# A change to a kernel

A Trainium2 kernel in raw Bass. Each change is traced through the code before it is run; then its result is given, and at the end why.

## The inputs

From the reference program:

~~~python
D_MODEL = 1024
BATCH = 1
SEQ = 256
DEPTH = 2
CTX_LEN = 256
GRID_W = 64
MLA_HEADS = 8
MLA_NOPE = 64
MLA_ROPE = 32
MLA_V = 64
MLA_QK = MLA_NOPE + MLA_ROPE
Q_LORA = 768
KV_LORA = 256
NA_HEADS = 8
NA_DIM = 64
NA_KH = 8
NA_KW = 16
D_FF = 4 * D_MODEL
N_BRANCH = 2
ROPE_BASE = 10000.0
ROPE_PAIRS = MLA_ROPE // 4
EPS = 1e-6
Q_BLOCK = 128
OFF_CQ = N_BRANCH * D_MODEL
OFF_CKV = OFF_CQ + Q_LORA
OFF_KR = OFF_CKV + KV_LORA
OFF_NA = OFF_KR + MLA_ROPE
IN_COLS = OFF_NA + 3 * NA_HEADS * NA_DIM
N_MEM = 256
GROUP_WIDTH = 512
D_MIX = 4 * GROUP_WIDTH
NORM_EPS = 1e-6
RET_HEADS = 4
RET_HEAD_DIM = 128
RET_CHUNK = 128
SSD_HEADS = 8
SSD_HEAD_DIM = 64
SSD_GROUPS = 2
SSD_STATE = 128
SSD_CONV = 4
SSD_CHUNK = 128
SSD_BC = SSD_GROUPS * SSD_STATE
SSD_CONV_DIM = GROUP_WIDTH + 2 * SSD_BC
SSD_NORM_GROUP = GROUP_WIDTH // SSD_GROUPS
DT_MIN = 1e-3
DT_MAX = 1e-1
A_INIT_MIN = 1.0
A_INIT_MAX = 16.0
SB_HEADS = 4
SB_HEAD_DIM = 128
SB_BLOCK = 128
MEM_HEADS = 4
MEM_HEAD_DIM = 128
def setup_inputs(seed=0):
    out = dict(first_inputs(seed))
    for name, value in second_inputs(seed + 1).items():
        if name != "x":
            out[name + "_2"] = value
    return out
def setup_inputs(seed=0):
    import zlib
    import numpy as np
    out = dict(_drawn_inputs(seed))
    spreads = {}
    factors = {'g_qa': 8.0,
     'g_mla_q': 8.0,
     'g_mla_k': 8.0,
     'g_na_q': 8.0,
     'g_na_k': 8.0,
     'rpb': 8.0,
     'pre_norm_g_2': 2.781,
     'post_norm_g_2': 4.782,
     'conv_b_2': 4.294,
     'd_skip_2': 200.0,
     'ssd_norm_g_2': 18.338,
     'mem_norm_g_2': 8.0}
    for name, (base, spread) in spreads.items():
        noise = np.random.default_rng([zlib.crc32(name.encode()), seed]).standard_normal(out[name].shape)
        drawn = base * np.exp(spread * noise) if base else spread * noise
        out[name] = jnp.asarray(drawn.astype(out[name].dtype))
    for name, factor in factors.items():
        out[name] = (out[name] * factor).astype(out[name].dtype)
    return out
~~~

## The kernel

This version passes the check below. Parts that the changes do not touch are left out, as marked.

~~~python
from contextlib import ExitStack
import numpy as np
import concourse.bass as bass
from concourse import mybir
F32 = mybir.dt.float32
ALU = mybir.AluOpType
ACT = mybir.ActivationFunctionType
AXX = mybir.AxisListType.X
P = 128
D, L, T, TC = 1024, 2, 256, 256
KT = D // P
TT = T + TC
# ... lines 13 to 34 left out
FIRST = 8
# ... lines 36 to 41 left out
GROUP = 3
# ... lines 43 to 196 left out
    at, out = 0, {}
# ... lines 198 to 201 left out
PARAMS, NPARAMS = columns([
# ... lines 203 to 205 left out
CONST, NCONST = columns([("ident", P), ("ones", P), ("eps", 1), ("one", 1), ("pair", P), ("rot", P), ("half", 2),
# ... lines 207 to 210 left out
def program(nc, dram, numbers):
    chunks, place = weight_chunks()
    ctx = ExitStack()
    with ctx:
# ... lines 215 to 228 left out
        def event(name, *key):
            assert not numbers or (name, *key) in numbers, (name, *key)
            return sem(name), numbers.get((name, *key), 1)
        def buffers(ring_name, items):
            rings[ring_name], freed[ring_name] = items, [None] * len(items)
        def take(eng, ring_name, key, until, among=None):
# ... lines 235 to 266 left out
        par = sb("par", [P, NPARAMS])
        con = sb("con", [P, NCONST])
# ... lines 269 to 300 left out
        h_hi1 = part("h_hi1", [P, KT, TT], yT_at)
        h_lo1 = part("h_lo1", [P, KT, TT], h_at)
# ... lines 303 to 343 left out
        def p(name, l=None):
            a, b = PARAMS[name]
            n = (b - a) // L if l is not None else b - a
            return par[:, a + (l or 0) * n:a + (l or 0) * n + n]
        def mod(l, s):
            return mod_ctx[:, l, :] if s else p("b_ada", l)
        def c(name):
            return con[:, CONST[name][0]:CONST[name][1]]
        ident, ones, pair, eps, one = c("ident"), c("ones"), c("pair"), c("eps"), c("one")
        cq = lowrank[:, 0:3072].rearrange("p (k t) -> p k t", k=6)
# ... lines 354 to 364 left out
        ada = wide[:, 0:16384].rearrange("p (j k c) -> p j k c", j=FIRST, k=KT)
# ... lines 366 to 372 left out
        heads1 = {"mq": mq, "mk": mk, "nq": nq, "nk": nk, "cq": cq, "ckv": ckv}
# ... lines 374 to 377 left out
        at = 2048 + 2 * HALF
# ... lines 379 to 425 left out
        def copied_by(name, l):
            return "copied1" if l and name in ("cq", "nq") else "copied"
# ... lines 428 to 431 left out
        def split_turn(l, i):
            out = []
            for c in range(1, 5):
                key = ("g1", l, 2 * c) if c < 4 else ("g2", l, 0)
                for a in range(2):
                    turn_of = FILL_FROM[l] + 2 * FILL_STEPS[l] * (c - 1) + 2 - l + a
                    if i == min(turn_of, 16 * len(groups(l)) - 1):
                        out.append((place[key][0], a))
# ... lines 440 to 442 left out
        def groups(l):
# ... lines 444 to 446 left out
            if l == 0:
                out.append(("mlac", mq, mk, mv, mla, 0, 2, 0))
                out.append(("nac", nq, nk, nv, na, 0, 2, 4))
            out.append(("na", nq, nk, nv, na, TC, 4, 4))
# ... lines 451 to 453 left out
        def _(pe):
            used = {"chunk": -1, "open": set()}
            def next_bank(*key, until, among=None):
                return take(pe, "bank", key, until, among)
# ... lines 458 to 465 left out
            def split_weights(key):
                i, off, nk, w = place[key]
                piece = (i, half_of(key)) if slots[i][0] == 1 else (i,)
                if piece != used["chunk"]:
                    used["chunk"] = piece
                    pe.wait_ge(*event("w_lo", *piece))
                used["open"].add(piece)
                if slots[i][0] == 3:
                    both = rounded(i), small_lo[:, slots[i][1], :]
                else:
                    both = [w_parts[slots[i][3]][:, a, :] for a in range(2)]
                return [v[:, off:off + nk * w].rearrange("p (k w) -> p k w", k=nk) for v in both]
            def split_product(ps, w, k, hi, lo, nk):
                pe.matmul(ps, w[0][:, k, :], hi, start=k == 0, stop=False)
                pe.matmul(ps, w[0][:, k, :], lo, start=False, stop=False)
                return pe.matmul(ps, w[1][:, k, :], hi, start=False, stop=k == nk - 1)
            def split_linear(ps, key, hi, lo, ready):
                w = split_weights(key)
                nk = place[key][2]
                for k in range(nk):
                    if ready:
                        pe.wait_ge(*event(*ready, k))
                    mm = split_product(ps, w, k, hi[:, k, :], lo[:, k, :], nk)
# ... lines 489 to 500 left out
            def linear(out, w, src, ready=None, first=True, last=True):
                nk = w.shape[1]
                for k in range(nk):
                    if ready:
                        pe.wait_ge(*event(*ready, k))
                    mm = pe.matmul(out, w[:, k, :], src(k), start=first and k == 0, stop=last and k == nk - 1)
                return mm
            def sum_squares(name, l, n, w, stationary=ones, among=None, idle=0):
                ps = next_bank("ss", name, l, until=("rs_log", name, l), among=among)
                idle_products(ps, w, idle)
                if n > 2:
                    pe.wait_ge(*event("square_used", name, l, n - 3))
                for k in range(max(0, n - 2), n):
                    if k == n - 1 or n <= 2:
                        pe.wait_ge(*event("squared", name, l, k))
# ... lines 516 to 524 stand in the diff
                pe.matmul(ps[:, 0:T], ones, given("sq", (name, l, KT - 2))[:, cut[a]], start=True, stop=False)
                pe.wait_ge(*event("squared", name, l, KT - 1, a))
                mm = pe.matmul(ps[:, 0:T], ones, given("sq", (name, l, KT - 1))[:, cut[a]], start=False, stop=True)
                mm.then_inc(*signal("psum_full", "ss", name, l, a))
            def half_tile(done, n, a, hi, lo, *key):
                ps = next_bank(*key, n, a, until=(done, *key[1:], n, a))
# ... lines 531 to 548 left out
            def rotate(key, rows, src, until, among=None):
                ps = next_bank(*key, until=until, among=among)
                mm = pe.matmul(ps[rows, 0:T], c("rot")[rows, rows], src, start=True, stop=True)
                full(mm, *key)
            def nv_tile(l, i, t):
                ps = next_bank("nv", l, i, t, until=("v_copied", "nv", l, i, t))
                for a in range(2):
                    w = split_weights(("nv", l, i, a))
                    for k in range(4):
                        hi, lo = (v[:, 4 * a + k, P * t:P * t + P] for v in (h_hi1, h_lo1))
# ... lines 559 to 562 left out
            def split_values(name, l, lw, i):
                banks = [next_bank(name, l, i, t, until=("v_copied", name, l, i, t)) for t in range(2)]
                for a in range(2):
                    w = split_weights((name, lw, i, a))
                    for t in range(2):
                        for k in range(4):
                            hi, lo = (v[:, 4 * a + k, P * t:P * t + P] for v in (h2_hi, h2_lo))
                            pe.matmul(banks[t][:, 0:256], hi, w[0][:, k, :], start=4 * a + k == 0, stop=False)
                            pe.matmul(banks[t][:, 0:256], hi, w[1][:, k, :], start=False, stop=False)
                            mm = pe.matmul(banks[t][:, 0:256], lo, w[0][:, k, :], start=False, stop=4 * a + k == KT - 1)
# ... lines 573 to 576 left out
            def softmax_attention(tiles, per, between=None, beyond=None, fill=None):
                open_pair = []
                turn_banks = TURN_BANKS if per == 4 else LATE_BANKS[lw]
                def values_behind(j):
# ... lines 581 to 587 left out
                    if u % 4 == 3:
                        ps = next_bank(tiles[j][0], "Y", u // 4, until=("y_copied", tiles[j][0], u // 4), among=VALUE_BANKS)
                        value_pair(tiles[j], j // 4, ps, 0)
                        open_pair.append((tiles[j], j // 4, ps))
# ... lines 592 to 619 left out
                full(value(ps, u // 2), g, "Y", u // 2)
            def value_pair(tile, unit, ps, half):
                g, u, nk, _, value = tile
                if half == 0:
                    pe.wait_ge(*event("probT", g, u))
# ... lines 625 to 633 stand in the diff
                                   start=k < STRIPS, stop=k >= KT - STRIPS)
                mm.then_inc(*signal("psum_full", "ada", l, j))
            def turn_modulation(l, j):
                ps = next_bank("adaT", l, j, until=("mod", l, j))
                row = given("tmp", ("ada", l, j))
                pe.wait_ge(*event("ada_copied", l, j))
                for i in range(2):
                    mm = pe.matmul(ps[:, 2 * i:2 * i + 2], row[:, P * i:P * i + P], strip_sum[:, 0:2], start=True, stop=True)
                mm.then_inc(*signal("psum_full", "adaT", l, j))
            def first_norm():
                for n in range(4):
                    ps = next_bank("c_row", n, until=("c_row", n))
                    pe.wait_ge(*event("c_diag", n))
                    full(pe.matmul(ps[:, :], ones, c_diag[:, 512 * n:512 * n + 512], start=True, stop=True), "c_row", n)
                pe.wait_ge(*event("silu_strip"))
                modulation(0, 4)
# ... lines 650 to 655 stand in the diff
                    mm.then_inc(*signal("square_summed", "n1", 0, k))
                turn_modulation(0, 5)
                pe.wait_ge(*event("square_used", "n1", 0, 5))
# ... lines 659 to 667 stand in the diff
            for l in range(L):
                t0 = q0(l)
                cw = TT - t0
                if l == 0:
                    pe.wait_ge(*event("silu_c"))
                    first_norm()
                banks = [next_bank("cq", l, i, until=(copied_by("cq", l), "cq", l, i)) for i in range(GROUP)]
                group_w = [split_weights(("cq", l, i)) for i in range(GROUP)]
                for k in range(KT):
# ... lines 677 to 693 stand in the diff
                def project(name, i, c0):
                    ps = next_bank(name, l, i, until=(copied_by(name, l), name, l, i))
                    full(split_linear(ps[:, 0:TT - c0], (name, l, i), h_hi1[:, :, c0:TT], h_lo1[:, :, c0:TT], None),
                         name, l, i)
                def project_heads(name, c0, behind=None):
# ... lines 699 to 705 left out
                def project_keys(behind=None):
# ... lines 707 to 713 left out
                    full(split_linear(ps[0:QK, :], ("kr", l), h_hi1, h_lo1, None), "kr", l, 0)
                for i in range(GROUP, 6):
                    project("cq", i, t0)
                if l == 0:
                    project_keys()
                    sum_squares("cq", l, 6, cw)
                    sum_squares("ckv", l, 2, TT)
                    project_heads("nq", t0)
                else:
                    project_heads("nq", t0, lambda: sum_squares("cq", l, 6, cw))
                    project_keys(lambda: head_sum("nq", 3, l, cw))
# ... lines 725 to 746 left out
                def query_sum(i):
                    ps = next_bank("ss", ("mq", i), l, until=("rs_log", ("mq", i), l), among=QUERY_BANKS)
                    pe.wait_ge(*event("q_added", l, i))
                    mm = pe.matmul(ps[:, 0:cw], pair, given("sq", (("mq", i), l, 0))[:, 0:cw], start=True, stop=True)
                    full(mm, "ss", ("mq", i), l)
                for i in range(6):
# ... lines 753 to 756 left out
                    for k in range(6):
                        if i == 0:
                            pe.wait_ge(*event("cq_lo", l, k))
                        mm = split_product(ps[:, 0:cw], w, k, cq_hi[k][:, t0:TT], cq_lo[:, k, t0:TT], 6)
# ... lines 761 to 793 left out
                gate_hi = h_hi1[:, :, t0:TT]
                b_hi, b_lo = b_high[l][:, :, t0:TT], b_parts[:, 1, :, t0:TT]
                def turn_tile(name, n, hi, lo, by, ready=None):
                    ps = next_bank(name, l, n, until=(by, name, l, n))
                    full(split_linear(ps[:, 0:cw], (name, l, n), hi, lo, ready if n == 0 else None), name, l, n)
                gate_bank = [None]
                def gate_step(i):
# ... lines 801 to 807 left out
                    for k in range(at * step, at * step + at):
                        if n == 0:
                            pe.wait_ge(*event("h_lo", "h", l, k))
                        mm = split_product(gate_bank[0][:, 0:cw], w, k, gate_hi[:, k, :], h_lo[:, k, :], KT)
# ... lines 812 to 818 left out
                banks = [next_bank("out", l, n, until=("x_attn", l, n)) for n in range(2)]
                weight = [split_weights(("out", l, n)) for n in range(2)]
                for k in range(KT):
                    pe.wait_ge(*event("b_lo", "yg", l, k))
                    last = [split_product(banks[n][:, 0:cw], weight[n], k, yg_hi[l][:, k, t0:TT], yg_lo[:, k, t0:TT], KT)
                            for n in range(2)]
                full(last[0], "out", l, 0, more=True)
                full(last[1], "out", l, 1)
                for n in range(2, KT if l else KT - 2):
                    ps = next_bank("out", l, n, until=("x_attn", l, n))
                    full(split_linear(ps[:, 0:cw], ("out", l, n), yg_hi[l][:, :, t0:TT], yg_lo[:, :, t0:TT], None), "out", l, n)
                if l:
                    sum_squares("n2", l, KT, cw, idle=3)
                else:
                    closing_tiles("x_attn", "n2", l, yg_hi[l], yg_lo, "out", l)
                for g in range(NG):
                    if g == 0:
                        banks = [next_bank("ff1", l, n, until=("relu", l, n)) for n in range(2)]
                        weight = [split_weights(("ff1", l, n)) for n in range(2)]
                        if l:
                            idle_products(banks[0], 0, 7)
                            for k in range(KT):
                                pe.wait_ge(*event("h_lo", "n2", l, k))
                                last = [split_product(banks[n][:, 0:cw], weight[n], k, h_hi[:, k, :], h_lo[:, k, :], KT)
                                        for n in range(2)]
                        else:
                            for a in range(2):
                                for k in range(KT):
# ... lines 847 to 849 left out
                                    last = [split_product(banks[n][:, cut[a]], weight[n], k, h_hi[:, k, cut[a]], h_lo[:, k, cut[a]], KT)
                                            for n in range(2)]
                        full(last[0], "ff1", l, 0, more=True)
                        full(last[1], "ff1", l, 1)
                    for n in range(GT * g + (0 if g else 2), GT * g + GT):
                        ps = next_bank("ff1", l, n, until=("relu", l, n))
                        full(split_linear(ps[:, 0:cw], ("ff1", l, n), h_hi, h_lo, None), "ff1", l, n)
# ... lines 857 to 859 left out
                    for n in range(KT - 2 if closing else KT):
                        ps = next_bank("ff2", l, g, n, until=("x_mlp", l, g, n))
                        full(split_linear(ps[:, 0:cw], ("ff2", l, g, n), b_hi, b_lo,
# ... lines 863 to 881 left out
            for lw in range(L):
# ... lines 883 to 901 left out
                banks = [next_bank(name, l, i, until=freed_by(name, l, i)) for name, i in PROJ2[0:2]]
                pair_w = [split_weights((name, lw, i)) for name, i in PROJ2[0:2]]
                for k in range(KT):
                    pe.wait_ge(*event("h2_lo", l, k))
                    last = [split_product(banks[a][:, 0:T], pair_w[a], k, h2_hi[:, k, :], h2_lo[:, k, :], KT) for a in range(2)]
                full(last[0], PROJ2[0][0], l, PROJ2[0][1], more=True)
                full(last[1], PROJ2[1][0], l, PROJ2[1][1])
# ... lines 909 to 943 left out
                def ssd_product(j):
# ... lines 945 to 948 left out
                    for k, (out, src) in enumerate(((slice(0, T), slice(0, T)), (slice(P, T), slice(T, W2)))):
                        for i in range(2):
                            hd = 2 * j + i
                            mm = pe.matmul(ps[64 * i:64 * i + 64, out], vals2["xs"][:, k, 64 * hd:64 * hd + 64],
                                           given("ssd_e", ("ssd_g", l, hd))[:, src], start=k == 0, stop=k == 1)
# ... lines 954 to 1068 left out
                def output_rows(banks, c, a):
                    w = split_weights(("out2", lw, c, a))
                    for t in range(2):
                        for i in range(2):
# ... lines 1073 to 1076 left out
                            pe.matmul(banks[t][:, :], hi, w[0][:, i, :], start=k == 0, stop=False)
                            pe.matmul(banks[t][:, :], hi, w[1][:, i, :], start=False, stop=False)
                            mm = pe.matmul(banks[t][:, :], lo, w[0][:, i, :], start=False, stop=k == 15)
# ... lines 1080 to 1092 left out
                if lw + 1 == L:
                    for j in range(1, 16):
                        if j in (1, 8):
                            banks = row_banks(1) if j == 8 else [bank(("out2", l, 0, t)) for t in range(2)]
                        output_rows(banks, j // 8, j % 8)
# ... lines 1098 to 1113 left out
        def _(sp):
            sp.dma_start(par[:, :], dram["par"]).then_inc(*signal("par_in", by=16))
            sp.dma_start(con[:, 0:NFIRST], dram["con"][:, 0:NFIRST]).then_inc(*signal("con_in", by=16))
            def first_chunk(j, after=None):
                if after is not None:
                    sp.wait_ge(*event(f"{'ada' if after in COLUMN_CHUNKS else 'rows'}_in{after}", after))
                name = f"ada_in{j}" if j in COLUMN_CHUNKS else f"rows_in{j}"
                sp.dma_start(ada[:, j, :, :], dram["ada"][j]).then_inc(*signal(name, j, by=16))
            def first_x(a, after):
                sp.wait_ge(*event(f"{'ada' if after in COLUMN_CHUNKS else 'rows'}_in{after}", after))
# ... lines 1124 to 1126 left out
            def weight_chunk(i):
                size = chunks[i][1]
                kd, slot, old, _, _ = slots[i]
                for j in old:
                    if slots[j][0] == 1:
                        sp.wait_ge(*event("w_lo", j, 1))
                    else:
                        sp.wait_ge(*event(*chunk_used(j)))
                to = small if kd > 1 else ring
                sp.dma_start(to[:, slot, 0:size], dram["w"][at[0]:at[0] + P * size].rearrange("(p s) -> p s", p=P)).then_inc(*signal(loaded(i), i, by=16))
                at[0] += P * size
            first_chunk(4)
            first_chunk(6)
            first_chunk(5)
# ... lines 1141 to 1149 stand in the diff
            sp.dma_start(con[:, NFIRST:], dram["con"][:, NFIRST:]).then_inc(*signal("con_rest_in", by=16))
            for i in range(GROUP, len(chunks)):
                weight_chunk(i)
            for t in range(2):
                for a in range(2):
# ... lines 1155 to 1183 left out
        def _(act):
# ... lines 1185 to 1190 left out
            def square(name, l, k, n, src):
# ... lines 1192 to 1195 left out
                act.activation(s[:, 0:src.shape[-1]], src, ACT.Square).then_inc(*signal("squared", name, l, k))
# ... lines 1197 to 1221 left out
            def modulation(l, j):
                row = take(act, "tmp", ("ada", l, j), ("psum_full", "adaT", l, j))
                act.wait_ge(*event("psum_full", "ada", l, j))
                act.activation(row[:, 0:256], bank(("ada", l, j))[:, 0:256], ACT.Copy).then_inc(*signal("ada_copied", l, j))
# ... lines 1226 to 1229 left out
            def softmax(tiles, per, between=None, spare=None):
                for i in range(len(tiles) + AHEAD):
                    if i >= AHEAD:
# ... lines 1233 to 1235 left out
                        if behind >= 0:
                            last, u, _ = tiles[behind]
                            act.wait_ge(*event("psum_full", last, "Y", u // per))
# ... lines 1239 to 1269 left out
            def split_weights(key, ahead=2, later=0):
                pieces, end = splits_until(split_next["at"], key, ahead, later)
                for i, a in pieces:
                    if slots[i][0] == 1:
                        split_half(i, a)
                        continue
                    _, slot, _, _, before = slots[i]
                    size = chunks[i][1]
                    act.wait_ge(*event(loaded(i), i))
                    for j in before:
                        for used in [chunk_used(j)] if slots[j][0] == 3 else [chunk_used(j, 0), chunk_used(j, 1)]:
                            act.wait_ge(*event(*used))
                    act.activation(rounded(i)[:, 0:size], small[:, slot, 0:size], ACT.Copy).then_inc(*signal("w_hi", i))
                split_next["at"] = max(split_next["at"], end)
# ... lines 1284 to 1287 left out
            for l in range(L):
                l_now[0] = l
                t0 = q0(l)
                cw = TT - t0
                def high_n2(k, a):
# ... lines 1293 to 1295 left out
                    act.activation(h_hi2[l][:, k, cut[a]], given("raw", ("n2", l, k, a))[:, cut[a]], ACT.Identity,
                                   bias=mod(l, a)[:, 24 + k:25 + k]).then_inc(*signal("h_hi", "n2", l, k, a))
                def norm2():
                    rms("n2", l, D, P, cw, ("scaled", "n2", l, KT - 1))
                    for k in range(KT):
# ... lines 1301 to 1304 left out
                        for s in ((1, 0) if t0 == 0 else (0,)):
                            cols = slice((1 - s) * TC, (1 - s) * TC + TC)
                            ins = act.activation(h_hi2[l][:, k, cols], r[:, cols], ACT.Identity,
                                                 bias=mod(l, s)[:, 24 + k:25 + k])
                        ins.then_inc(*signal("h_hi", "n2", l, k))
                if l == 0:
# ... lines 1311 to 1313 left out
                    modulation(0, 4)
                    modulation(0, 5)
                    act.wait_ge(*event("x_in0"))
                    for k in range(4):
                        first_square(k)
# ... lines 1319 to 1329 stand in the diff
                        square("n1", l, k, KT, x[:, k, :])
                    split_weights(("cq", l, 3), 1)
                def high_h(j):
                    k, _, both = streams(l)[j]
                    if l and j < KT:
                        act.wait_ge(*event("scaled", "n1", l, j))
                        act.activation(h_hi1[:, k, cut[0]], given("raw", ("n1", l, k))[:, cut[0]], ACT.Identity,
                                       bias=mod(l, 0)[:, k:k + 1]).then_inc(*signal("h_hi", "n1", l, j))
                        return
                    act.wait_ge(*event("scaled", "n1", l, j))
                    for s in both:
                        cols = slice((1 - s) * TC, (1 - s) * TC + TC)
                        ins = act.activation(h_hi1[:, k, cols], h[:, k, cols], ACT.Identity, bias=mod(l, s)[:, k:k + 1])
# ... lines 1343 to 1345 left out
                else:
                    for j in range(KT):
                        if j in (2, 4, 6):
                            modulation(0, j // 2)
                        act.wait_ge(*event("mod", 0, j // 2))
                        high_h(j)
                    act.wait_ge(*event("con_rest_in"))
                    split_weights(("cq", 0, GROUP), 1)
                def projected(name, i, n, c0):
                    split_weights((name, l, i), 3)
                    key = ((name, i), l, 0, 1) if n == 1 else (name, l, i, n)
                    if l and name in ("cq", "nq"):
# ... lines 1358 to 1368 left out
                def high_cq(k):
                    act.wait_ge(*event("normed", "cq", l, k))
                    act.activation(cq_hi[k][:, t0:TT], cq[:, k, t0:TT], ACT.Copy).then_inc(*signal("cq_hi", l, k))
# ... lines 1372 to 1394 left out
                for i in range(6):
                    projected("cq", i, 6, t0)
# ... lines 1397 to 1399 left out
                if l == 0:
                    projected_keys()
                    rms("cq", l, QL, P, cw, ("normed", "cq", l, 5))
                    rms("ckv", l, KVL, P, TT, ("normed", "ckv", l, 1))
                    projected_heads("nq", t0)
                else:
                    projected_heads("nq", t0, lambda: rms("cq", l, QL, P, cw, ("normed", "cq", l, 5)))
# ... lines 1407 to 1430 left out
                def query_rms(i):
                    rms(("mq", i), l, QK, P, cw, ("roped", "mq", l, 2 * i + 1))
                for i in range(6):
# ... lines 1434 to 1437 left out
                    ps = bank(("mq", l, i))[:, 0:cw]
                    for a in range(2 if part_of == 0 else 0):
                        v = take(act, "sq", ("rope", 2 * g + a, l), ("q_added", l, 2 * g + a))
                        act.activation(v[:, 0:cw], ps, ACT.Square, scale=c("half")[:, a:a + 1]).then_inc(*signal("rope_squared", l, 2 * g + a))
# ... lines 1442 to 1460 left out
                def gate_exp1(n):
                    act.wait_ge(*event("psum_full", "g1", l, n))
                    act.activation(gate1(n)[:, t0:TT], bank(("g1", l, n))[:, 0:cw], ACT.Exp, scale=-1.0).then_inc(*signal("gate_exp", "g1", l, n))
# ... lines 1464 to 1473 left out
                for n in range(KT):
# ... lines 1475 to 1479 left out
                    act.activation(e[:, 0:cw], bank(("g2", l, n))[:, 0:cw], ACT.Exp, scale=-1.0).then_inc(*signal("gate_exp", "g2", l, n))
                    logistic(gate1(n)[:, t0:TT], "gate_one", "gate_sig", "g1", l, n)
                    logistic(e[:, 0:cw], "gate_one", "gate_sig", "g2", l, n)
# ... lines 1483 to 1740 left out
        def _(dve):
# ... lines 1742 to 1757 left out
            def scale_norm(name, l, k, dst, gain, rows, w, slot, last=True):
# ... lines 1759 to 1800 left out
            def split_weights(key, ahead=2, later=0):
                pieces, end = splits_until(split_next["at"], key, ahead, later)
                for i, a in pieces:
                    if slots[i][0] == 1:
                        split_half(i, a)
                        continue
                    _, slot, _, _, _ = slots[i]
                    size = chunks[i][1]
                    dve.wait_ge(*event("w_hi", i))
                    dve.tensor_tensor(small_lo[:, slot, 0:size], small[:, slot, 0:size],
                                      rounded(i)[:, 0:size].bitcast(F32), ALU.subtract).then_inc(*signal("w_lo", i))
                split_next["at"] = max(split_next["at"], end)
            def low_ff(k, src, cols, l, g):
                dve.wait_ge(*event("b_hi", "ff", l, g, k))
                dve.tensor_tensor(b_parts[:, 1, k, cols], src, b_high[l][:, k, cols].bitcast(F32),
# ... lines 1816 to 1828 left out
            then(dve.tensor_scalar(cq_last[:, 0:KT * STRIP // 2], con[:, 0:KT * STRIP // 2], 0.0, None, ALU.mult))
            then(dve.tensor_scalar(cq_last[:, KT * STRIP // 2:KT * STRIP], con[:, 0:KT * STRIP // 2], 0.0, None, ALU.mult))
# ... lines 1831 to 1837 left out
            def first_row(b):
                j = b // 2
                w = ada[:, j, :, :].rearrange("p k c -> p (k c)")[:, D * (b % 2):D * (b % 2) + D]
                dve.wait_ge(*event(f"rows_in{j}", j))
                row_products(0, b, w)
            def first_rows(j):
                dve.wait_ge(*event(f"rows_in{j}", j))
                for s in range(2):
                    dve.wait_ge(*event("c_row", 2 * s + 1))
                    for a in range(2):
                        w = ada[:, j, :, :].rearrange("p k c -> p (k c)")[:, D * a:D * a + D]
# ... lines 1849 to 1862 left out
            def row_modulation(b, n):
                cols = slice(b, b + n)
                dve.wait_ge(*event("row_used", 0, b + n - 1))
                for s in (1, 0):
                    ins = dve.tensor_tensor(mod(0, s)[:, cols], mod_sum[:, 0, s, cols], p("b_ada", 0)[:, cols], ALU.add)
# ... lines 1868 to 1883 left out
            def late_modulation(l, first, end):
                dve.wait_ge(*event("row_used", l, end - 1))
                late = slice(first, end)
                dve.tensor_tensor(mod(l, 1)[:, late], mod_sum[:, l, 1, late], p("b_ada", l)[:, late],
                                  ALU.add).then_inc(*signal("late_mod", l, first))
                dve.wait_ge(*event("late_mod", l, first))
                then(dve.tensor_tensor(mod(l, 0)[:, late], mod_sum[:, l, 0, late], mod(l, 0)[:, late], ALU.add))
            def modulation(l, j):
                a = bank(("adaT", l, j))[:, 0:4].rearrange("p (n s) -> p n s", s=2)
                dve.wait_ge(*event("psum_full", "adaT", l, j))
                for s in (1, 0):
                    ins = dve.tensor_tensor(mod(l, s)[:, 2 * j:2 * j + 2], a[:, :, s], p("b_ada", l)[:, 2 * j:2 * j + 2],
                                            ALU.add)
                ins.then_inc(*signal("mod", l, j))
# ... lines 1898 to 1900 left out
            for l in range(L):
                t0 = q0(l)
                cw = TT - t0
                def scale_h(j):
                    k, _, both = streams(l)[j]
                    if l and j < KT:
                        r = take(dve, "raw", ("n1", l, k), ("h_lo", "n1", l, k))
                        dve.scalar_tensor_tensor(r[:, cut[0]], x[:, k, cut[0]], amp[:, 0, k, 0:1], given("rs", ("n1", l))[:, cut[0]],
                                                 ALU.mult, ALU.mult).then_inc(*signal("scaled", "n1", l, j))
                        return
                    for s in both:
                        cols = slice((1 - s) * TC, (1 - s) * TC + TC)
                        ins = dve.scalar_tensor_tensor(h[:, k, cols], x[:, k, cols], amp[:, 0, k, s:s + 1],
                                                       given("rs", ("n1", l))[:, cols], ALU.mult, ALU.mult)
                    ins.then_inc(*signal("scaled", "n1", l, j))
                def low_h(j):
                    k, _, both = streams(l)[j]
                    dve.wait_ge(*event("h_hi", "n1", l, j))
                    if l and j < KT:
                        if j == 0:
                            dve.wait_ge(*event("psum_full", "ff2", l - 1, NG - 1, KT - 1, 1))
                        dve.scalar_tensor_tensor(h_lo1[:, k, cut[0]], given("raw", ("n1", l, k))[:, cut[0]], mod(l, 0)[:, k:k + 1],
                                                 h_hi1[:, k, cut[0]].bitcast(F32), ALU.add,
                                                 ALU.subtract).then_inc(*signal("h_lo", "n1", l, j))
                        return
                    for s in both:
                        cols = slice((1 - s) * TC, (1 - s) * TC + TC)
                        ins = dve.scalar_tensor_tensor(h_lo1[:, k, cols], h[:, k, cols], mod(l, s)[:, k:k + 1],
                                                       h_hi1[:, k, cols].bitcast(F32), ALU.add, ALU.subtract)
                    ins.then_inc(*signal("h_lo", "n1", l, j))
                if l == 0:
                    first_rows(6)
                    first_row(14)
                    modulation(0, 4)
# ... lines 1935 to 1941 left out
                    modulation(0, 5)
                def closing_half(base, done, norm, nl, a, n, *key):
                    cols = cut[a]
                    dve.wait_ge(*event("psum_full", *key, n, a))
                    dve.scalar_tensor_tensor(x[:, n, cols], bank((*key, n, a))[:, 0:T], mod(key[1], a)[:, base + n:base + n + 1],
# ... lines 1947 to 1975 left out
                def gains(which, g, l):
                    for s in range(2):
                        at = 8 + 24 * which
                        then(dve.scalar_tensor_tensor(amp[:, which, :, s], mod(l, s)[:, at:at + 8], 1.0, p(g, l),
                                                      ALU.add, ALU.mult))
                def ready_modulation():
                    late_modulation(1, 0, 48)
                    gains(0, "g_attn", 1)
                    gains(1, "g_mlp", 1)
                if l == 0:
# ... lines 1986 to 2005 stand in the diff
                    split_weights(("ff2", l - 1, NG - 1, KT - 1))
                    ready_modulation()
                    closing_norm(40, "x_mlp", "n1", l, scale_h, low_h, lambda i: split_weights(("cq", l, i), 1),
                                 "ff2", l - 1, NG - 1)
                    dve.wait_ge(*event("rs", "n1", l, 1))
                    for j in range(KT, 2 * KT - 2):
                        scale_h(j)
# ... lines 2013 to 2015 left out
                def projected(name, i, c0):
                    split_weights((name, l, i), 3)
                    if not (l and name in ("cq", "nq")):
# ... lines 2019 to 2026 left out
                def low_cq(k):
                    dve.wait_ge(*event("cq_hi", l, k))
                    dve.tensor_tensor(cq_lo[:, k, t0:TT], cq[:, k, t0:TT], cq_hi[k][:, t0:TT].bitcast(F32),
# ... lines 2030 to 2069 left out
                def scale_cq():
                    dve.wait_ge(*event(copied_by("cq", l), "cq", l, 5))
                    scale_rank("cq", 6, t0, "g_qa")
                for i in range(6):
                    projected("cq", i, t0)
                    if l and i > 1:
                        if i < 4:
                            scale_h(2 * KT + i - 4)
                        low_h(KT + 2 * i - 4)
                    if i > 1:
                        add_square("cq", l, i - 1, cw)
                    if l and i > 1:
                        low_h(KT + 2 * i - 3)
# ... lines 2083 to 2123 left out
                def add_rope(i):
                    v = given("sq", (("mq", i), l, 0))[:, 0:cw]
                    dve.wait_ge(*event("rope_squared", l, i))
                    dve.wait_ge(*event("squared", ("mq", i), l, 0))
                    dve.tensor_tensor(v, v, given("sq", ("rope", i, l))[:, 0:cw], ALU.add).then_inc(*signal("q_added", l, i))
                def scale_query(h):
# ... lines 2130 to 2134 left out
                    dve.scalar_tensor_tensor(mq[0:NOPE, h, t0:TT], bank(("mq", l, 3 * g + 1 + i % 2))[r, 0:cw], gq[r, l:l + 1],
                                             rs[r, 0:cw], ALU.mult, ALU.mult)
                    if h % 2 == 0:
                        dve.wait_ge(*event("q_roped", l, g))
                    dve.tensor_tensor(mq[NOPE:QK, h, t0:TT], quad(g)[at:at + ROPE, t0:TT], rs[at:at + ROPE, 0:cw],
                                      ALU.mult).then_inc(*signal("roped", "mq", l, h))
                def gain_quad(g):
                    dve.wait_ge(*event("psum_full", "mq", l, 3 * g))
                    dve.tensor_scalar(quad(g)[:, t0:TT], bank(("mq", l, 3 * g))[:, 0:cw], gq[:, 4 + l:5 + l], None,
# ... lines 2144 to 2175 left out
                def with_tile(g, u):
# ... lines 2177 to 2183 left out
                    for k in range(each * (i - first), each * (i - first) + each):
                        if 0 <= k < KT:
                            dve.tensor_copy(h_parts[:, 1, k, t0:TT], h_lo1[:, k, t0:TT]).then_inc(*signal("h_lo", "h", l, k))
# ... lines 2187 to 2201 left out
                def merge(name, other, n):
                    e = gate1(n)[:, t0:TT] if name == "g1" else given("tmp", (name, l, n))[:, 0:cw]
                    dve.wait_ge(*event("psum_full", other, l, n))
                    dve.wait_ge(*event("gate_sig", name, l, n))
                    dve.tensor_tensor(e, e, bank((other, l, n))[:, 0:cw], ALU.mult).then_inc(*signal("merged", other, l, n))
# ... lines 2207 to 2209 left out
                for n in range(KT):
# ... lines 2211 to 2214 left out
                    one_plus(given("tmp", ("g2", l, n))[:, 0:cw], "gate_exp", "gate_one", "g2", l, n)
# ... lines 2216 to 2226 left out
                def residual(n, base, done, *key):
                    dve.wait_ge(*event("psum_full", *key))
                    for s in ((1, 0) if t0 == 0 else (0,)):
                        cols = slice((1 - s) * TC, (1 - s) * TC + TC)
                        ins = dve.scalar_tensor_tensor(
                            x[:, n, cols], bank(key)[:, cols.start - t0:cols.stop - t0],
                            mod(l, s)[:, base + n:base + n + 1], x[:, n, cols], ALU.mult, ALU.add)
# ... lines 2234 to 2287 left out
                for g in range(NG):
                    for n in range(GT * g, GT * g + GT + 1):
                        if n < GT * g + GT:
                            r = take(dve, "raw", ("ff", l, n), ("b_lo", "ff", l, g, n % GT))[:, t0:TT]
                            dve.wait_ge(*event("psum_full", "ff1", l, n))
                            dve.tensor_scalar(r, bank(("ff1", l, n))[:, 0:cw], 0.0, None, ALU.max).then_inc(*signal("relu", l, n))
# ... lines 2294 to 2578 left out
def lay_out(a):
# ... lines 2580 to 2609 left out
    par = np.zeros((P, NPARAMS), np.float32)
# ... lines 2611 to 2632 left out
    ada = np.ascontiguousarray(np.stack([
# ... lines 2634 to 2640 left out
def constants():
    i = np.arange(P)
    con = np.zeros((P, NCONST), np.float32)
# ... lines 2644 to 2693 left out
~~~

## The check

Each version is built for the chip and then run in the instruction-level simulator with its race detector on. The run must end, and the outputs must be finite and agree with the reference within bounds. A version can fail by a data race, a semaphore race, a deadlock, NaN or inf, wrong values, a read of memory that it has not written, or a refusal by the build. The simulator fills memory that was never written with NaN and refuses most reads of bytes that still belong to an earlier tile.

## Change 1, to the kernel above

~~~diff
--- before.py
+++ after.py
@@ -516,9 +516,9 @@
                     mm = pe.matmul(ps[:, 0:w], stationary, given("sq", (name, l, k))[:, 0:w],
                                    start=k == max(0, n - 2), stop=k == n - 1)
                 full(mm, "ss", name, l)
-            def idle_products(ps, at, n):
+            def idle_products(ps, at, n, src=par):
                 for _ in range(n):
-                    pe.matmul(ps[:, at:at + 192], par[:, 0:P], par[:, 0:192], start=True, stop=True)
+                    pe.matmul(ps[:, at:at + 192], src[:, 0:P], src[:, 0:192], start=True, stop=True)
             def half_sum(name, l, a):
                 ps = next_bank("ss", name, l, a, until=("rs_log", name, l, a))
                 pe.wait_ge(*event("square_used", name, l, KT - 3, a))
@@ -625,9 +625,10 @@
                 mm = value(ps, u // 4, probT_pair[unit % 2], range(nk // 2 * half, nk // 2 * half + nk // 2))
                 if half:
                     full(mm, g, "Y", u // 4)
-            def modulation(l, j):
+            def modulation(l, j, idle=0):
+                ps = next_bank("ada", l, j, until=("ada_copied", l, j))
+                idle_products(ps, 256, idle, con)
                 pe.wait_ge(*event(f"ada_in{j}", j))
-                ps = next_bank("ada", l, j, until=("ada_copied", l, j))
                 for k in range(KT):
                     at = STRIP * (k % STRIPS)
                     mm = pe.matmul(ps[at:at + STRIP, 0:256], silc_strip[:, k, :], ada[:, j, k, :],
@@ -650,6 +651,7 @@
                 modulation(0, 5)
                 turn_modulation(0, 4)
                 ps = next_bank("ss", "n1", 0, until=("rs_log", "n1", 0))
+                idle_products(ps, 0, 12, con)
                 for k in range(4):
                     pe.wait_ge(*event("squared", "n1", 0, k))
                     mm = pe.matmul(ps[:, 0:TT], ones, given("sq", ("n1", 0, k))[:, 0:TT], start=k == 0, stop=False)
@@ -659,9 +661,9 @@
                 pe.matmul(ps[:, 0:TT], ones, given("sq", ("n1", 0, 6))[:, 0:TT], start=False, stop=False)
                 pe.wait_ge(*event("squared", "n1", 0, 7))
                 full(pe.matmul(ps[:, 0:TT], ones, given("sq", ("n1", 0, 7))[:, 0:TT], start=False, stop=True), "ss", "n1", 0)
-                modulation(0, 0)
+                modulation(0, 0, 2)
                 turn_modulation(0, 0)
-                modulation(0, 1)
+                modulation(0, 1, 6)
             pe.wait_ge(*event("par_in"))
             idle_products(rings["bank"][7], 0, 5)
             pe.wait_ge(*event("con_in"))
@@ -677,17 +679,15 @@
                     if l and k == 6:
                         half_sum("n1", l, 1)
                     pe.wait_ge(*event("h_lo", "n1", l, k))
-                    last = [split_product(banks[i][:, 0:cw], group_w[i], k, h_hi1[:, k, t0:TT], h_lo1[:, k, t0:TT], KT)
-                            for i in range(GROUP)]
-                    if l == 0 and k == 0:
-                        turn_modulation(0, 1)
-                    if l == 0 and k == 1:
-                        modulation(0, 2)
-                    if l == 0 and k == 2:
-                        turn_modulation(0, 2)
-                        modulation(0, 3)
-                    if l == 0 and k == 3:
-                        turn_modulation(0, 3)
+                    last = []
+                    for i in range(GROUP):
+                        last.append(split_product(banks[i][:, 0:cw], group_w[i], k, h_hi1[:, k, t0:TT],
+                                                  h_lo1[:, k, t0:TT], KT))
+                        if l == 0 and i == 0 and k in (0, 2, 4):
+                            turn_modulation(0, k // 2 + 1)
+                    if l == 0 and k in (1, 3):
+                        modulation(0, k // 2 + 2)
+                    if l == 0 and k == KT - 1:
                         pe.wait_ge(*event("con_rest_in"))
                 for i in range(GROUP):
                     full(last[i], "cq", l, i, more=i < GROUP - 1)
@@ -1141,9 +1141,10 @@
             first_chunk(7)
             first_x(0, 4)
             first_x(1, 6)
+            for i in range(GROUP - 1):
+                weight_chunk(i)
             first_chunk(0, 5)
-            for i in range(GROUP):
-                weight_chunk(i)
+            weight_chunk(GROUP - 1)
             first_chunk(1, 7)
             first_chunk(2, 0)
             first_chunk(3, 1)
@@ -1319,11 +1320,10 @@
                     act.wait_ge(*event("x_in1"))
                     for k in range(4, KT):
                         first_square(k)
-                    split_weights(("cq", 0, 0), 1)
+                    split_weights(("cq", 0, 0), GROUP - 1)
                     rms("n1", l, D, P, TT, ("scaled", "n1", l, KT - 1))
                     modulation(0, 0)
-                    split_weights(("cq", 0, 1), 1)
-                    split_weights(("cq", 0, 2), 1)
+                    split_weights(("cq", 0, GROUP - 1), 1)
                 else:
                     for k in range(KT - 2):
                         act.wait_ge(*event("x_mlp", l - 1, NG - 1, k))
@@ -1986,20 +1986,18 @@
                     dve.wait_ge(*event("mod", l, 5))
                     dve.wait_ge(*event("row_mod", 12))
                     gains(0, "g_attn", 0)
-                    split_weights(("cq", 0, 0), 1)
+                    split_weights(("cq", 0, 0), GROUP - 1)
                     dve.wait_ge(*event("rs", "n1", l))
                     scale_h(0)
                     modulation(0, 0)
-                    split_weights(("cq", 0, 1), 1)
-                    for j in range(1, KT + 1):
-                        if j < KT:
-                            scale_h(j)
-                        if j == 1:
-                            split_weights(("cq", 0, 2), 1)
-                        if j in (3, 5, 7):
-                            modulation(0, j // 2)
-                        dve.wait_ge(*event("mod", 0, (j - 1) // 2))
-                        low_h(j - 1)
+                    scale_h(1)
+                    split_weights(("cq", 0, GROUP - 1), 1)
+                    for j in range(KT):
+                        low_h(j)
+                        if j + 2 < KT:
+                            scale_h(j + 2)
+                        if j % 2 == 0 and j + 2 < KT:
+                            modulation(0, j // 2 + 1)
                     dve.wait_ge(*event("con_rest_in"))
                     split_weights(("cq", 0, GROUP), 1)
                 else:
~~~

### Trace

1. Hunks in order.
   - `idle_products` gains `src=par`.
   - PE `modulation` takes its bank before the `ada_in` wait and writes idle products at columns 256:448 of it, read from `con`.
   - `first_norm` adds 12 idle products to the "ss" bank. `modulation(0, 0, 2)` and `modulation(0, 1, 6)` add 2 and 6.
   - The first cq loop moves the turns to i == 0 of k = 0, 2, 4, `modulation` 2 and 3 to k = 1, 3, and the `con_rest_in` wait to k = 7.
   - SP issues weight chunks 0 and 1 before `first_chunk(0, 5)`.
   - ACT splits two cq chunks before `rms`, and the third after `modulation(0, 0)`.
   - DVE splits likewise, reorders `scale_h`, `modulation` and `low_h`, and drops `dve.wait_ge(*event("mod", 0, (j - 1) // 2))`.

2. New operand `con`. The products read `con[:, 0:128]` and `con[:, 0:192]`, which hold "ident" (0:128) and half of "ones" (128:256). Could those bytes be unwritten? The writer is `sp.dma_start(con[:, 0:NFIRST], ...)`, signalled by `con_in`. PE runs `pe.wait_ge(*event("con_in"))` before `for l in range(L)`, and `first_norm()` is called inside that loop. The value of `NFIRST` is left out, but `first_norm` already multiplies by `ones`, up to column 256, with `con_rest_in` not yet waited for, so the range 0:192 lies in the first part. The later DMA writes only `con[:, NFIRST:]`. The operands are SBUF tensors built like `par`, and the 192-column output is within one bank. This closes.

3. Idle products against accumulation in the ada bank. `take` comes first, so the previous holder's release is waited for before the idle write. Each product is `start=True, stop=True` and finishes before the real group begins. The Trainium skill's PSUM page says a first matmul clears written-bits for the whole bank on the quadrants it touches. Would that destroy a partial sum? None is open: the ada group's matmuls all follow. The first ones have `start=k < STRIPS` and reset the bits on their own strips. ACT reads only columns 0:256, after `psum_full`. The last idle column is 256 + 192 = 448, below 512. This closes.

4. Idle products in the "ss" bank. Columns 0:192 are written 12 times, then k = 0 uses `start=k == 0` over 0:512 on all 128 partitions and overwrites them. The skill's tensor engine page states that matmuls start and complete in program order, so these PSUM writes land in issue order. This closes.

5. Bank order. Do the takes change order? Before: three cq banks, adaT 1, ada 2, adaT 2, ada 3, adaT 3. After: turn 1 at k = 0, ada 2 at k = 1, turn 2 at k = 2, ada 3 at k = 3, turn 3 at k = 4. The sequence is identical. Putting `next_bank` before the `ada_in` wait only swaps two waits. The `ada_in` increment comes from SP, whose early waits are on DMA arrivals alone, so no cycle arises from that swap.

6. SP reordering. The order is now chunks 0, 1, then ada 0 after arrival 5, then chunk 2, then ada 1. `at[0]` still advances 0, 1, 2, so the DRAM offsets are the same. The semaphores of the ada chunks are named per j, and the weight chunks keep their mutual order. Could chunk 0 or 1 overwrite live bytes by going earlier? The wait it moves ahead of concerns only the arrival of ada 5, which frees nothing in `small`. This closes as far as the printed lines go.

7. Splits. `split_weights(("cq", 0, 0), GROUP - 1)` asks for ahead = 2. `splits_until` is left out, but ACT and DVE call it with the same arguments in the same sequence. ACT waits `loaded(i)`, rounds and signals `w_hi`; DVE waits `w_hi` and signals `w_lo`. If the call reached chunk 2 early, SP would still deliver it without depending on ACT or DVE. All three rounded chunks are live together in `group_w`, so chunk 1 does not need chunk 0's place. The layout of `rounded` and `small_lo` against earlier scratch is left out; no printed line shows an overlap.

8. Deadlock over the three engines, first trip. DVE does `scale_h(0)`, `modulation(0, 0)`, `scale_h(1)`, split of chunk 2, then `low_h(0)`, which waits `h_hi` 0. ACT supplies it after `mod` 0 and `scaled` 0. PE then passes `h_lo` 0, issues product i = 0 and reaches `turn_modulation(0, 1)`, which waits `ada_copied` 1. ACT has done `high_h(0)` and `high_h(1)`, since `scaled` 1 was given before the DVE loop, and copies ada 1 at its j = 2; PE filled that bank in `first_norm`. DVE meanwhile does `scale_h(2)` and waits adaT 1, which the turn signals. No cycle.

9. Middle trips. At DVE j = 1, `low_h(1)` and `scale_h(3)` run; PE k = 1 passes and fills ada 2. ACT j = 2 and 3 need `mod` 1 and `scaled` 2, 3, all given. At DVE j = 2, `low_h(2)` lets PE k = 2 reach turn 2. That turn needs ACT's copy of ada 2 at ACT j = 4, after `high_h(3)`, which needs `scaled` 3 and `mod` 1, both already given. DVE's `modulation(0, 2)` then gets adaT 2. `scale_h(4)` precedes it.

10. Last trips. PE k = 3 passes on `low_h(3)` and fills ada 3; DVE then does `scale_h(5)`. DVE j = 4 gives `h_lo` 4, PE issues turn 3 after ACT copies ada 3 at its j = 6; `high_h(5)` before it needs `scaled` 5, already given. DVE has issued `scale_h(6)` and then takes `mod` 3. At j = 5, `low_h(5)` and `scale_h(7)`. At j = 6 and 7 the condition `j + 2 < KT` fails, and only `low_h` runs. All eight indices are scaled and lowered once, and `modulation` runs for 1, 2, 3 at j = 0, 2, 4.

11. The removed DVE wait on `mod`. `low_h(j)` reads `mod(l, s)[:, k:k + 1]`, written by DVE's own `modulation`. The Trainium skill's vector engine page warns that a same-engine read after a write is not safe without a semaphore. Is there still one? `low_h` opens with `dve.wait_ge(*event("h_hi", "n1", l, j))`. ACT issues that `h_hi` only after `act.wait_ge(*event("mod", 0, j // 2))`, whose increment is attached to the second of the two `modulation` instructions, s = 0; ACT also reads both columns itself. For j = 2: DVE mod 1 signals, ACT waits, ACT signals `h_hi` 2, DVE waits. The chain mod, ACT, h_hi covers every j from 0 to 7. `h[:, j]` is covered the same way through `scaled`. This closes through ACT.

12. The moved `con_rest_in` wait. Does PE read the rest of `con` in k = 4 to 7? With `l == 0` and k = 4 to 7 the loop reads weights, `h_hi1`, `h_lo1` and, in the turn, `row` and `strip_sum`. The turn for chunk 4 already uses `strip_sum` in `first_norm`, before any such wait. Later users follow k = 7. `full(last[i], ...)` still gets three instructions, those of k = 7, because `last = []` is reset each trip. This closes.

13. Weighing. The riskiest new access is `low_h`'s read of `mod` without its own wait, closed by ACT's wait on `mod` before `h_hi`. Next is the idle write in the ada bank, closed by `next_bank` before it and `start=k < STRIPS` after it. What is left is the unseen layout behind the earlier split of chunk 1. The forecast is that the version passes.

Verdict before the run: it passes the check (chance of passing: 88 in 100).

### Result

The version passed the check. It also gave the right result on a Trainium2 chip.

## Why change 1 passed

A near version failed with a data race:

~~~text
RaceCondition: Single-core race (core 0)
WRITE(par) without proper synchronization with prior op READ(par) which is PE instruction #39, but this WRITE is only synchronized with PE instructions through #27.
Prior Instruction I-131 :  PE Matmult out=[dt.float32@bank7_set:[[512, 128], [1, 192]]] in=[dt.float32@par_set:[[252, 128], [1, 192]], dt.float32@par_set:[[252, 128], [1, 128]]] start_tensor_calc=True stop_tensor_calc=True tile_size=(128, 128) tile_position=(0, 0) 
Current Instruction I-17886 : DVE TensorTensor out=[dt.float32@par_set+24:[[252, 128], [1, 2]]] in=[dt.float32@bank6_set:[[512, 128], [2, 2]], dt.float32@par_set+24:[[252, 128], [1, 2]]] op=AluOpType.add  update:S[mod]++1
~~~

From that version to this one:

~~~diff
--- before.py
+++ after.py
@@ -517,7 +517,7 @@
                                    start=k == max(0, n - 2), stop=k == n - 1)
                 full(mm, "ss", name, l)
-            def idle_products(ps, at, n):
+            def idle_products(ps, at, n, src=par):
                 for _ in range(n):
-                    pe.matmul(ps[:, at:at + 192], par[:, 0:P], par[:, 0:192], start=True, stop=True)
+                    pe.matmul(ps[:, at:at + 192], src[:, 0:P], src[:, 0:192], start=True, stop=True)
             def half_sum(name, l, a):
                 ps = next_bank("ss", name, l, a, until=("rs_log", name, l, a))
@@ -628,5 +628,5 @@
             def modulation(l, j, idle=0):
                 ps = next_bank("ada", l, j, until=("ada_copied", l, j))
-                idle_products(ps, 256, idle)
+                idle_products(ps, 256, idle, con)
                 pe.wait_ge(*event(f"ada_in{j}", j))
                 for k in range(KT):
@@ -652,5 +652,5 @@
                 turn_modulation(0, 4)
                 ps = next_bank("ss", "n1", 0, until=("rs_log", "n1", 0))
-                idle_products(ps, 0, 12)
+                idle_products(ps, 0, 12, con)
                 for k in range(4):
                     pe.wait_ge(*event("squared", "n1", 0, k))
~~~

The riskiest point is what the twelve idle products in `first_norm` read while DVE is already writing modulation. `mod(l, 0)` returns `p("b_ada", l)`, a slice of `par`, so DVE `modulation` writes into `par`. It waits only for `psum_full` of "adaT", which PE signals in `turn_modulation`.

In the near version, `idle_products(ps, 0, 12)` stood right after `turn_modulation(0, 4)` and read `par[:, 0:192]`. The message shows a DVE write of two columns at `par_set+24`, ordered with PE only through #27, against PE read #39. The gap, 39 - 27 = 12, equals the twelve products, so the write is likely `modulation(0, 4)` and #27 the end of its turn.

`idle_products(ps, 0, 12, con)` and `src[:, 0:P], src[:, 0:192]` remove that read. In the printed lines the only writes of `con` are the two DMAs: the first is waited for through `con_in`, and the second fills only `con[:, NFIRST:]`. The products in `modulation` were moved to `con` too; whether they alone would race was not run.

The earlier `idle_products(rings["bank"][7], 0, 5)` keeps `par`, and precedes the turn whose signal DVE awaits. The rule, that a write needs an order after earlier reads, comes from the message.

The trace in hindsight. The forecast was right. Step 2 decided it, with "The later DMA writes only `con[:, NFIRST:]`", though it asked about unwritten bytes and never about writers during the read. The trace did not note that `mod(l, 0)` lies in `par`, which is why the source matters. Step 11 correctly closed the removed `mod` wait through `h_hi`. Steps 6 and 7 rested on left-out slot layout, `splits_until` and `rounded`; the pass settles those doubts for this build in the simulator, and the chip run gave the right result.

To carry over. When filler matmuls are added to keep the tensor engine busy, check every engine that later writes the bytes they read, through aliases such as `mod` into `par`, for a wait that orders the write after the last filler read.
